# A change to a kernel

A Trainium2 kernel in raw Bass for eight cores. Each change is traced through the code before it is run; then its result is given, and at the end why.

## The inputs

From the reference program:

~~~python
D_MODEL = 2048
BATCH = 4
SEQ = 2048
DEPTH = 2
DEC_BATCH = 32
DEC_SEQ = 1
PAST_LEN = 16384
MIX_WIDTH = D_MODEL
ATTN_WIDTH = MIX_WIDTH // 2
GM_WIDTH = MIX_WIDTH - ATTN_WIDTH
HEAD_DIM = 64
N_HEADS = ATTN_WIDTH // HEAD_DIM
N_KV_HEADS = N_HEADS // 4
GQA_GROUP = N_HEADS // N_KV_HEADS
WINDOW = 128
ROPE_THETA = 10000.0
CHUNK = 128
GM_HEADS = 8
GM_HD = GM_WIDTH // GM_HEADS
D_FF = 11 * D_MODEL // 4
CONV_W = 3
KV_WIDTH = N_KV_HEADS * HEAD_DIM
IN_COLS = ATTN_WIDTH + 2 * KV_WIDTH + 2 * GM_WIDTH
EPS = 1e-6
NEG = -1e30
def setup_inputs(seed: int = 0) -> dict:
    key = jax.random.key(seed)
    ks = jax.random.split(key, 24)
    nrm = lambda k, shape, s: jax.random.normal(k, shape, dtype=jnp.float32) * s
    D = D_MODEL
    return {
        "x_prompt": nrm(ks[0], (BATCH, SEQ, D), 1.0),
        "x_sample": nrm(ks[1], (DEC_BATCH, DEC_SEQ, D), 1.0),
        "cache_k": nrm(ks[2], (DEPTH, DEC_BATCH, WINDOW, N_KV_HEADS, HEAD_DIM), 1.0),
        "cache_v": nrm(ks[3], (DEPTH, DEC_BATCH, WINDOW, N_KV_HEADS, HEAD_DIM), 1.0),
        "state_conv": nrm(ks[4], (DEPTH, DEC_BATCH, CONV_W - 1, D_FF), 1.0),
        "c_prompt": nrm(ks[5], (BATCH, D), 1.0),
        "c_sample": nrm(ks[6], (DEC_BATCH, D), 1.0),
        "w_ada": nrm(ks[7], (DEPTH, D, 6 * D), 0.3 * D ** -0.5),
        "b_ada": nrm(ks[8], (DEPTH, 6 * D), 0.02),
        "g_norm1": 1.0 + nrm(ks[9], (DEPTH, D), 0.02),
        "g_norm2": 1.0 + nrm(ks[10], (DEPTH, D), 0.02),
        "w_in": nrm(ks[11], (DEPTH, D, IN_COLS), D ** -0.5),
        "gm_gain": 1.0 + nrm(ks[12], (DEPTH, GM_WIDTH), 0.02),
        "gm_ws": nrm(ks[13], (DEPTH, GM_HEADS, CHUNK, CHUNK), CHUNK ** -0.5),
        "gm_bs": 1.0 + nrm(ks[14], (DEPTH, GM_HEADS, CHUNK), 0.02),
        "sinks": nrm(ks[15], (DEPTH, N_HEADS), 1.0),
        "w_out": nrm(ks[16], (DEPTH, MIX_WIDTH, D), MIX_WIDTH ** -0.5),
        "w_gate": nrm(ks[17], (DEPTH, D, D_FF), D ** -0.5),
        "w_up": nrm(ks[18], (DEPTH, D, D_FF), D ** -0.5),
        "conv_w": nrm(ks[19], (DEPTH, CONV_W, D_FF), CONV_W ** -0.5),
        "conv_b": nrm(ks[20], (DEPTH, D_FF), 0.02),
        "w_down": nrm(ks[21], (DEPTH, D_FF, D), D_FF ** -0.5),
        "g_final": 1.0 + nrm(ks[22], (D,), 0.02),
    }
~~~

## The kernel

This version passes the check below. Parts that the changes do not touch are left out, as marked.

~~~python
import contextlib
import numpy as np
import concourse.bass as bass
import concourse.mybir as mybir
from concourse.bass_utils import run_bass_kernel_spmd
F32 = mybir.dt.float32
BF16 = mybir.dt.bfloat16
AF = mybir.ActivationFunctionType
ALU = mybir.AluOpType
AX = mybir.AxisListType
D = 2048
NCH = 16
DFF = 5632
NFF = 44
SG = 4
C0 = 124
X0 = 252
PC = 1408
HW = PC - C0 + SG
XW = PC - X0 + SG
PAST = 16384
# ... lines 22 to 28 stand in the diff
    return list(zip(cut[:-1], cut[1:]))
TABLE = [("cT", 80), ("b", 192), ("g", 80), ("cw", 264), ("cb", 88), ("sk", 32), ("skr", 4), ("w00", 16), ("flag", 1),
# ... lines 31 to 45 left out
def slab_list():
    out = [("ada", 0, j) for j in FIRST]
# ... lines 48 to 62 stand in the diff
                out += [("dn", l, fc // 4 - 1, (fc % 4) // 2)]
            if l == 0:
                out += [("ada", 1, j) for j in ada_beside(fc)]
# ... lines 66 to 69 left out
SLABS = slab_list()
SLAB = {k: s for s, k in enumerate(SLABS)}
class Counts:
    def __init__(self, nc, es, noted):
        self.nc, self.es, self.noted = nc, es, noted
# ... lines 75 to 80 left out
    def up(self, name, key=None, by=1):
        sem = self.sem(name)
        self.n[name] += by
        self.now[name, key] = self.n[name]
        return sem, by
    def at(self, name, key=None):
        sem = self.sem(name)
# ... lines 88 to 99 stand in the diff
    return home, before
def emit(nc, es, noted):
    def din(name, shape):
        return nc.dram_tensor(name, list(shape), F32, kind="ExternalInput").ap()
    def dout(name, shape):
        return nc.dram_tensor(name, list(shape), F32, kind="ExternalOutput").ap()
    w_all = din("w_all", [len(SLABS), 128, 4096])
    x0_d = din("x0", [128, NCH, X0 - C0])
    x_d = din("x", [128, NCH, XW])
# ... lines 109 to 114 left out
    wsT_d = din("wsT", [2, 128, 8 * 128])
    gain_d = din("gain", [2, 1024])
# ... lines 117 to 121 left out
    gmvs_o = dout("gmvs", [2, SG, 1024])
    akeep_o = dout("akeep", [2, 128, NFF * 6])
# ... lines 124 to 134 stand in the diff
    table = sb("table_s", [128, TABW])
    tableb = sb("tableb_s", [128, TABBW], BF16)
# ... lines 137 to 141 left out
    eps = sb("eps", [128, 1])
    sacc = sb("sacc", [128, NCH, SG])
# ... lines 144 to 149 stand in the diff
    def tabb(name, a=0, b=None):
        o, w = TABB[name]
        return tableb[:, o + a:o + (w if b is None else b)]
    ident, ones, mean = tabb("ident"), tabb("ones"), tabb("mean")
    bank = [es.enter_context(nc.psum_tensor("P%d" % i, [128, 512], F32)) for i in range(8)]
# ... lines 155 to 157 left out
    busy = [("banks", None)] * 8
    at_bank = {}
    def nxt():
        b = turn[0]
        turn[0] = (b + 1) % around[0]
        return b
    home, before = slab_homes(noted)
    nth = [1 + home[:s].count(home[s]) for s in range(len(SLABS))]
    finished = [0]
    def done(s, name, key):
        T.now["order", s] = finished[0]
        T.now["done", s] = (name, key)
        finished[0] += 1
# ... lines 171 to 176 stand in the diff
    def slab(s, k):
        return ring[home[s]][:, :].rearrange("p (k n) -> p k n", k=k)
    hc = lambda g: g - C0
    xc = lambda g: g - X0
    def pe_ada(l, j):
        s = SLAB["ada", l, j]
        b = nxt()
        at_bank["ada", l, j] = b
        pe_slab(s)
        pe.wait_ge(*at(*busy[b]))
        v = slab(s, 16)
        for q in range(2):
            for c in range(NCH):
                ins = pe.matmul(bank[b][:, q * 8:q * 8 + 5], v[:, c, q * 128:(q + 1) * 128], scT[:, c, :], start=(c == 0),
                                stop=(c == NCH - 1))
        ins.then_inc(*up("ada_mm", (l, j)))
        done(s, "ada_mm", (l, j))
        busy[b] = ("ada_add", (l, j))
    def dve_ada(l, j):
        b = at_bank["ada", l, j]
        dve.wait_ge(*at("ada_mm", (l, j)))
        dve.tensor_tensor(out=modT[:, l, 2 * j:2 * j + 2, :],
                          in0=bank[b][:, 0:16].rearrange("p (q n) -> p q n", q=2)[:, :, 0:5],
                          in1=tab("b", l * 96 + 2 * j, l * 96 + 2 * j + 2).unsqueeze(2).to_broadcast([128, 2, 5]),
                          op=ALU.add).then_inc(*up("ada_add", (l, j)))
    def dve_gain(l, pi):
        off = 16 if pi == 0 else 64
# ... lines 204 to 229 left out
        for name, key in ready:
# ... lines 231 to 248 left out
        busy[q] = ("nrm_sqrt", (nm, n))
# ... lines 250 to 265 left out
        for name, key in h_free:
# ... lines 267 to 302 left out
        for name, key in h_free:
# ... lines 304 to 318 left out
    def prologue():
# ... lines 320 to 394 left out
        def pe_side():
            pe.wait_ge(*at("scT"))
            pe.wait_ge(*at("tableb_in"))
            around[0] = 4
            for k, j in enumerate(FIRST):
                pe_ada(0, j)
                if k < 4:
                    for n in range(nt):
                        pe_mean(nt * k + n)
            around[0] = 8
# ... lines 405 to 415 left out
        def dve_side():
            dve.memset(sacc[:, :, :], 0.0).then_inc(*up("banks"))
            dve.memset(eps[:, :], EPS).then_inc(*up("eps"))
            dve.wait_ge(*at("table_in"))
            dve.tensor_scalar(out=nsk[:, :], in0=tab("sk"), scalar1=-1.0, scalar2=None, op0=ALU.mult).then_inc(*up("nsk", 0))
            dve.tensor_scalar(out=nskr[:, :], in0=tab("skr"), scalar1=-1.0, scalar2=None, op0=ALU.mult).then_inc(
                *up("nsk", 1))
            for j in FIRST[:FREE]:
                dve_ada(0, j)
            for n in range(nt):
                norm_dve_root(nm, n)
            for k in range(8):
                for j in FIRST[max(2 * k, FREE):2 * k + 2]:
                    dve_ada(0, j)
                dve_pair(k)
        def pool_side():
            pool.dma_start(out=tableb[:, :], in_=tableb_d).then_inc(*up("tableb_in", None, 16))
# ... lines 433 to 438 stand in the diff
        kb0, qb0, o0 = L["kb"], L["qb"], L["o0"]
        qh = 128 * qb0 - 4
        NK = 11 - kb0
        kvs = list(range(kb0, 11)) + ["small"]
        qs = list(range(qb0, 11)) + ["small"]
        nq = len(qs)
        WX = PC + SG - o0
        offs = [0]
        def mem(name, shape, dt=F32):
            size = int(np.prod(shape[1:])) * (4 if dt == F32 else 2)
            t = place("%s_%d" % (name, l), offs[0], shape, dt)
            offs[0] += -(-size // 32) * 32
            return t
# ... lines 452 to 455 left out
        kb = [mem("kb%d" % i, [128, 128], BF16) for i in range(2)]
# ... lines 457 to 471 left out
        o_out = offs[0]
        PT = [mem("PT%d" % i, [128, 8, 128], BF16) for i in range(2)]
# ... lines 474 to 481 stand in the diff
            if b != "small":
                return b - 1
            return 10 + l + (1 if kind == "q" else 0)
        def rows(b):
            return 8 if b == "small" else 128
        def pe_kv(p, n):
# ... lines 488 to 494 left out
            pe.wait_ge(*at(*busy[q]))
# ... lines 496 to 536 left out
        def pe_qtr(p, n):
# ... lines 538 to 541 left out
            src = qb[n % 2]
# ... lines 543 to 612 left out
        def pe_values(p, n):
# ... lines 614 to 630 left out
            else:
                pe.wait_ge(*at("p_T", (l, p, n, 0)))
                pe.wait_ge(*at("p_Td", (l, p, n, 1)))
                for i in range(2):
                    for par in range(2):
                        for kc in range(2):
                            ins = pe.matmul(bank[q][64 * par:64 * par + 64, i * 256:(i + 1) * 256],
                                            V[:, qs[n] - 1 - kb0 + kc, i * 64:(i + 1) * 64],
                                            PT[i][:, par * 4 + kc * 2:par * 4 + kc * 2 + 2, :], start=(kc == 0),
# ... lines 640 to 645 stand in the diff
                pe_slab(SLAB["kv", l, p])
                for t in range(len(kvs) + 1):
# ... lines 648 to 653 left out
                for t in range(nq + 4):
                    if t < nq:
                        pe_q(p, t)
                    if 0 <= t - 2 < nq:
# ... lines 658 to 663 stand in the diff
                        pe_ada(0, ada[8 * p + t - 1][2])
                    if 0 <= t - 2 < nq:
                        pe_scores(p, t - 2)
            around[0] = 8
        def act_exp(p, n):
            if qs[n] == "small":
# ... lines 670 to 672 left out
                act.activation(out=Ps[:, :], in_=bank[q][0:64, 0:136], func=AF.Exp, bias=s[0:64, 1, 0:1], scale=0.125,
                               accum_out=s[0:64, 3, 0:1]).then_inc(*up("exp", (l, p, n, 1)))
# ... lines 675 to 715 left out
        def act_o(p, n):
# ... lines 717 to 719 left out
            src = bank[q][:, 0:512].rearrange("p (c n) -> p c n", c=4)
            if b == "small":
                src = bank[q][:, 0:32].rearrange("p (c n) -> p c n", c=4)
# ... lines 723 to 726 left out
            else:
                act.activation(out=actA[:, 4 * p:4 * p + 4, ac(128 * b):ac(128 * b) + 128], in_=src,
                               func=AF.Copy).then_inc(*up("o_T", (l, p, n)))
        def act_kv(p, n):
# ... lines 731 to 735 left out
            if b in (10, "small"):
                f = vf if b == 10 else vs_
                act.activation(out=f[0:R, :], in_=bank[q][0:R, 128:256], func=AF.Copy).then_inc(*up("v_f32", (l, p, n)))
            act.activation(out=dst, in_=bank[q][0:R, 128:256], func=AF.Copy).then_inc(*up("v_copy", (l, p, n)))
        def act_kT(p, n):
# ... lines 741 to 743 left out
            act.wait_ge(*at("k_tr", (l, p, n)))
# ... lines 745 to 750 stand in the diff
            for p in range(2):
                if p:
                    act.wait_ge(*at("pv_mm", (l, p - 1, nq - 1)))
# ... lines 754 to 759 left out
                for t in range(nq + 4):
                    if 0 <= t - 3 < nq:
                        act_exp(p, t - 3)
                    if 0 <= t - 2 < nq:
# ... lines 764 to 769 stand in the diff
            x = src.rearrange("p (h a f) -> p h a f", h=nh, a=2)
            cb = tab("cos", ri * 32, ri * 32 + 32)[0:R, :].unsqueeze(1).to_broadcast([R, 2 * nh, 32])
# ... lines 772 to 778 left out
            dve.tensor_tensor(out=b[:, :, 1, :], in0=x[:, :, 0, :], in1=sn, op=ALU.mult).then_inc(*up("rope_t", key))
            dve.wait_ge(*at("rope_t", key))
            return dve.tensor_tensor(out=dst, in0=a, in1=tb[0:R, 0:64 * nh], op=ALU.add)
        def dve_small_h():
            dve.wait_ge(*at("h_act", (nm, len(TILES[nm]) - 1, 3)))
# ... lines 784 to 829 left out
        def dve_small_q(p):
            n = nq - 1
            q = at_bank["qtr", p, n]
            src = bankb[q][0:64, 0:64].rearrange("p (i r) -> p i r", i=2)
# ... lines 834 to 897 left out
        def dve_pT(p, n):
# ... lines 899 to 902 left out
            if n:
                dve.wait_ge(*at("pv_mm", (l, p, n - 1)))
            else:
# ... lines 906 to 911 stand in the diff
            dve.memset(Qz[:, :, :], 0.0).then_inc(*up("Qz_zero", l))
            for p in range(2):
# ... lines 914 to 917 left out
                for t in range(nq + 4):
# ... lines 919 to 926 left out
                    if 0 <= t - 3 < nq:
# ... lines 928 to 936 stand in the diff
                elif l:
                    pool.wait_ge(*at("down_mm", (0, 10, 15, 2)))
                    pool.wait_ge(*at("keep_out", 0))
                pool.dma_start(out=cK[:, :, :].rearrange("p k n -> p (k n)"), in_=ckT_d[l, p]).then_inc(
                    *up("cache_in", (l, p, 0), 16))
                pool.dma_start(out=cV[:, :, :].rearrange("p k n -> p (k n)"), in_=cv_d[l, p]).then_inc(
                    *up("cache_in", (l, p), 16))
# ... lines 944 to 949 stand in the diff
                sp.wait_ge(*at("k_f32", (l, p, n10)))
                sp.dma_start(out=kwin_o[l, :, cols], in_=kf[:, :]).then_inc(*up("kv_out", (l, p, 0), 16))
                sp.wait_ge(*at("v_f32", (l, p, n10)))
                sp.dma_start(out=vwin_o[l, :, cols], in_=vf[:, :]).then_inc(*up("kv_out", (l, p, 1), 16))
                sp.wait_ge(*at("k_f32", (l, p, nsm)))
                sp.dma_start(out=kws_o[l, :, 127, cols], in_=ks_[4:8, :]).then_inc(*up("kv_out", (l, p, 2), 16))
# ... lines 956 to 962 stand in the diff
        dve.wait_ge(*at(*wait))
        ins = dve.scalar_tensor_tensor(out=xT[:, m, xc(a):xc(a) + p], in0=bank[b][:, 0:p],
                                       scalar=modT[:, l, gate + m, 0:1], in1=xT[:, m, xc(a):xc(a) + p], op0=ALU.mult,
                                       op1=ALU.add)
        if z == PC + SG:
            ins = dve.tensor_copy(out=sacc[:, m, :], in_=bank[b][:, p:w])
        ins.then_inc(*up(*mark))
    def dve_samples(l, gate, wait, key):
        dve.wait_ge(*at(*wait))
        dve.tensor_tensor(out=sacc[:, :, :], in0=sacc[:, :, :], in1=modT[:, l, gate:gate + 16, 1:5], op=ALU.mult).then_inc(
            *up("x_s1", key))
        dve.wait_ge(*at("x_s1", key))
        dve.tensor_tensor(out=xT[:, :, xc(PC):xc(PC) + SG], in0=xT[:, :, xc(PC):xc(PC) + SG], in1=sacc[:, :, :],
                          op=ALU.add).then_inc(*up("x_s2", key))
    def pe_out(l, kind, act_of, order, tiles, extra):
        seen = []
        o0 = LAYER[l]["o0"]
        for n, (j, ti) in enumerate(order):
# ... lines 981 to 986 left out
            for mi in range(4):
# ... lines 988 to 990 left out
                pe.wait_ge(*at(*busy[b]))
# ... lines 992 to 994 left out
                ins.then_inc(*up("out_mm", (l, kind, m, ti)))
# ... lines 996 to 1064 stand in the diff
                pe_slab(s)
            v = slab(s, 16)
            for ti, (a, z) in enumerate(tiles):
                q = nxt()
                at_bank["u", h, ti] = q
                pe.wait_ge(*at(*busy[q]))
                for c in range(NCH):
                    ins = pe.matmul(bank[q][:, 0:z - a], v[:, c, (h % 2) * 128:(h % 2) * 128 + 128], hT[:, c, hc(a):hc(z)],
                                    start=(c == 0), stop=(c == NCH - 1))
# ... lines 1074 to 1081 stand in the diff
                at_bank["sg", h, x] = q
                pe.wait_ge(*at(*busy[q]))
# ... lines 1084 to 1180 stand in the diff
            for h in range(8):
# ... lines 1182 to 1204 stand in the diff
            for n in [NG - 1, NG - 2] + list(range(NG - 2)):
                b = groups[n]
# ... lines 1207 to 1211 left out
                else:
                    ins = dve.scalar_tensor_tensor(out=Gall[:, :, n, :], in0=Gall[:, :, n, :], scalar=rstd[:, n, 1:2],
                                                   in1=gain[:, :].rearrange("p (h c) -> p h c", h=8), op0=ALU.mult,
# ... lines 1215 to 1243 stand in the diff
                    norm_dve_root(nm2, ti - 1)
                    norm_dve_apply(nm2, ti - 1, [("u_mm", (l, 7, 2))])
# ... lines 1246 to 1269 stand in the diff
        f0 = L["f0"]
        fw = lambda g: g - f0
        tiles = pairs(L["fcut"])
# ... lines 1273 to 1306 left out
        def pe_side():
            for fc in range(NFF):
# ... lines 1309 to 1311 left out
                dn = downs(fc)
# ... lines 1313 to 1385 left out
            dve_into_x(l, 80, m, at_bank["dn", g, m, ti], *tiles[ti], ("down_mm", (l, g, m, ti)),
                       ("down_add", (l, g, m, ti)))
# ... lines 1388 to 1474 left out
        def pool_side():
            for key in SLABS[SLAB["gu", l, 0]:SLAB["dn", l, 10, 1] + 1]:
                pool_slab(SLAB[key])
        def sp_side():
# ... lines 1479 to 1482 left out
            sp.dma_start(out=skeep_o[l], in_=st[:, 1, :, :].rearrange("p f s -> p (f s)")).then_inc(
                *up("keep_out", (l, 0), 16))
            for k in range(4):
                sp.dma_start(out=kws_o[l, k, 0:127, :], in_=cache_k[l, k, 1:128, :]).then_inc(*up("keep_out", (l, 1, k), 16))
                sp.dma_start(out=vws_o[l, k, 0:127, :], in_=cache_v[l, k, 1:128, :]).then_inc(*up("keep_out", (l, 2, k), 16))
            sp.wait_ge(*at("akeep", (l, NFF - 1)))
            sp.dma_start(out=akeep_o[l], in_=akeep[:, :, :].rearrange("p f s -> p (f s)")).then_inc(*up("keep_out", l, 16))
            if l == 1:
                for n, (a, z) in enumerate(tiles):
                    for c4 in range(4):
                        sp.wait_ge(*at("fin_y", (n, c4)))
                        sp.dma_start(out=y_o[:, 4 * c4:4 * c4 + 4, a - f0:z - f0],
                                     in_=xT[:, 4 * c4:4 * c4 + 4, xc(a):xc(z)]).then_inc(*up("y_out", (n, c4), 16))
                sp.wait_ge(*at("y_out", (2, 3)))
                sp.wait_ge(*at("keep_out", 1))
# ... lines 1498 to 1510 stand in the diff
    first = bass.Bass("TRN2", target_bir_lowering=False)
    with contextlib.ExitStack() as es:
        noted = emit(first, es, None)
# ... lines 1514 to 1524 left out
def _slab(key, w):
    kind, l = key[0], key[1]
# ... lines 1527 to 1558 left out
    for s, key in enumerate(SLABS):
# ... lines 1560 to 1580 left out
    def putb(name, a, rows=128):
# ... lines 1582 to 1601 left out
        bi, half = ci // 2, ci % 2
# ... lines 1603 to 1643 left out
    R = res.results
# ... lines 1645 to 1653 left out
        bi, half = ci // 2, ci % 2
# ... lines 1655 to 1671 left out
~~~

## The check

Each version is built for the chip and then run in the instruction-level simulator with its race detector on. The run must end, and the outputs must be finite and agree with the reference within bounds. A version can fail by a data race, a semaphore race, a deadlock, NaN or inf, wrong values, a read of memory that it has not written, or a refusal by the build. The simulator fills memory that was never written with NaN and refuses most reads of bytes that still belong to an earlier tile.

## Change 1, to the kernel above

~~~diff
--- before.py
+++ after.py
@@ -22,7 +22,9 @@
 EPS = 1e-6
 NEG = -1e30
 NS = 4
+FAR = 2
 REGION = 48000
+AWAY = 3
 LAYER = [dict(kb=1, qb=2, o0=252, n0=252, f0=254, cut=[252, 639, 1026, 1412], fcut=[254, 639, 1026, 1412]),
          dict(kb=2, qb=3, o0=382, n0=382, f0=384, cut=[382, 727, 1070, 1412], fcut=[384, 727, 1070, 1412])]
 def pairs(cut):
@@ -48,15 +50,13 @@
     for l in range(2):
         rest = [("ada", 0, j) for j in range(16, 48)] if l == 0 else []
         for p in range(2):
-            out += [("kv", l, p), ("q", l, p, 0), ("q", l, p, 1)]
+            out += [("kv", l, p), ("q", l, p, 0), ("q", l, p, 1), ("gv", l, p, 0), ("gv", l, p, 1)]
             out += rest[8 * p:8 * p + 8]
-        out += [("oa", l, j) for j in range(4)]
-        for ps in range(2):
-            out += [("gv", l, ps, 0), ("gv", l, ps, 1)]
-            out += rest[16 + 4 * ps:20 + 4 * ps]
         for i in range(4):
-            out += [("u", l, i)] + rest[24 + 2 * i:26 + 2 * i]
-        out += [("og", l, j) for j in range(4)]
+            out += [("u", l, i)] + rest[16 + i:17 + i]
+        for j in range(4):
+            out += [("oa", l, j)] + rest[20 + 2 * j:22 + 2 * j]
+        out += [("og", l, j) for j in range(4)] + rest[28:32]
         for fc in range(NFF):
             out += [("gu", l, fc)]
             if fc >= 4 and fc % 2 == 0:
@@ -88,12 +88,21 @@
         return sem, (self.noted[name, key] if self.noted is not None else 1)
 def slab_homes(noted):
     home, before = [], []
-    inside = [None] * NS
-    for s in range(len(SLABS)):
+    inside = [None] * (NS + 2 * FAR)
+    for s, key in enumerate(SLABS):
+        l, homes = key[1], range(NS)
+        if key in [("gu", 0, 0), ("gu", 1, 0)]:
+            inside[NS:NS + FAR] = [s] * FAR
+        elif key in [("kv", 0, 0), ("kv", 1, 0)]:
+            inside[NS + FAR:] = [s] * FAR
+        elif SLAB["gu", l, 2] <= s < SLAB["dn", l, 10, 0]:
+            homes = range(NS + FAR)
+        elif SLAB["kv", l, 0] < s < SLAB["u", l, 0]:
+            homes = list(range(NS)) + [NS + FAR, NS + FAR + 1]
         if noted is None:
             q = s % NS
         else:
-            q = min(range(NS), key=lambda i: -1 if inside[i] is None else noted["order", inside[i]])
+            q = min(homes, key=lambda i: -1 if inside[i] is None else noted["order", inside[i]])
         home.append(q)
         before.append(inside[q])
         inside[q] = s
@@ -124,11 +133,13 @@
     skeep_o = dout("skeep", [2, 128, NFF * 4])
     kws_o = dout("kws", [2, 4, 128, 256])
     vws_o = dout("vws", [2, 4, 128, 256])
+    x_keep = nc.dram_tensor("x_keep", [128, NCH - AWAY, XW], F32, kind="Internal").ap()
     T = Counts(nc, es, noted)
     up, at = T.up, T.at
     pe, act, dve, pool, sp = nc.tensor, nc.scalar, nc.vector, nc.gpsimd, nc.sync
     def sb(name, shape, dt=F32):
         return es.enter_context(nc.sbuf_tensor(name, list(shape), dt))
+    x_at = -(-nc.sbuf_base // 32) * 32
     xT = sb("xT", [128, NCH, XW])
     hT = sb("hT", [128, NCH, HW], BF16)
     ring = [sb("ring%d" % i, [128, 4096], BF16) for i in range(NS)]
@@ -144,6 +155,12 @@
     stage0 = -(-nc.sbuf_base // 32) * 32
     def place(name, off, shape, dt=F32):
         return nc.alloc_sbuf_tensor_at(name, list(shape), dt, offset=stage0 + off)
+    ring += [place("far%d" % i, 22432 + 8192 * i, [128, 4096], BF16) for i in range(FAR)]
+    def place_away(name, off, shape, dt=F32):
+        size = int(np.prod(shape[1:])) * (4 if dt == F32 else 2)
+        assert off + size <= (NCH - AWAY) * XW * 4
+        return nc.alloc_sbuf_tensor_at(name, list(shape), dt, offset=x_at + AWAY * XW * 4 + off)
+    ring += [place_away("away%d" % i, 8192 * i, [128, 4096], BF16) for i in range(FAR)]
     def tab(name, a=0, b=None):
         o, w = TAB[name]
         return table[:, o + a:o + (w if b is None else b)]
@@ -171,6 +188,8 @@
     def pool_slab(s):
         if before[s] is not None:
             pool.wait_ge(*(at(*noted["done", before[s]]) if noted is not None else at("ada_mm", 0)))
+        if home[s] >= NS + FAR and before[s] == SLAB["kv", 1, 0]:
+            pool.wait_ge(*at("x_kept", 2))
         pool.dma_start(out=ring[home[s]][:, :], in_=w_all[s]).then_inc(T.sem("slab%d_in" % home[s]), 16)
     def pe_slab(s):
         pe.wait_ge(T.sem("slab%d_in" % home[s]), 16 * nth[s])
@@ -433,6 +452,31 @@
             for j in FIRST:
                 pool_slab(SLAB["ada", 0, j])
         sp_side(), pe_side(), act_side(), dve_side(), pool_side()
+    ACTA = 29440
+    def mixing_memory(l):
+        groups = list(range(LAYER[l]["kb"], 11)) + ["s"]
+        NG = len(groups)
+        off = [8192 * FAR]
+        def mem(name, shape, dt=F32):
+            size = int(np.prod(shape[1:])) * (4 if dt == F32 else 2)
+            t = place_away("%s_%d" % (name, l), off[0], shape, dt)
+            off[0] += -(-size // 32) * 32
+            return t
+        M = dict(groups=groups, NG=NG, ggf=mem("ggf", [128, 1024]), ggs=mem("ggs", [SG, 1024]), gain=mem("gain_t", [128, 1024]),
+                 wraw=mem("wraw", [128, 8, 128]))
+        M["rows"] = off[0] // (4 * XW)
+        M.update(wm=mem("wm", [128, 8, 128], BF16), junk=mem("junk", [128, 512], BF16), ssq=mem("ssq", [128, NG, 2]),
+                 rstd=mem("rstd", [128, NG, 2]), wsd=mem("wsd", [SG, 8, SG], BF16),
+                 Gall=mem("Gall", [128, 8, NG, 128], BF16))
+        def gelu(ps, n):
+            b = groups[n]
+            if b == "s":
+                return M["ggs"][0:SG, ps * 512:ps * 512 + 512]
+            if b == 10:
+                return M["ggf"][:, ps * 512:ps * 512 + 512]
+            return M["Gall"][:, 4 * ps:4 * ps + 4, n, :]
+        M["gelu"] = gelu
+        return M
     def attention(l):
         nm = (l, 0)
         L = LAYER[l]
@@ -474,8 +518,10 @@
         offs[0], o_end = o_out, offs[0]
         kf, ks_, vf, vs_ = [mem("st_" + c, [128, 128]) for c in ("kf", "ks", "vf", "vs")]
         offs[0] = o_end
-        actA = mem("actA", [128, 8, WX], BF16)
-        assert offs[0] <= REGION, offs[0]
+        assert offs[0] <= ACTA, offs[0]
+        actA = place("actA_%d" % l, ACTA, [128, 8, WX], BF16)
+        M = mixing_memory(l)
+        NG = M["NG"]
         ac = lambda g: g - o0
         ada = [("ada", 0, j) for j in range(16, 32)] if l == 0 else []
         def rope_index(kind, b):
@@ -640,6 +686,25 @@
                                             stop=(kc == 1))
             ins.then_inc(*up("pv_mm", (l, p, n)))
             busy[q] = ("o_T", (l, p, n))
+        def pe_gv(ps, n):
+            b = M["groups"][n]
+            R = SG if b == "s" else 128
+            q = nxt()
+            at_bank["gv", ps, n] = q
+            pe.wait_ge(*at(*busy[q]))
+            g0 = hc(PC) if b == "s" else hc(128 * b)
+            for half in range(2):
+                s = SLAB["gv", l, ps, half]
+                if n == 0:
+                    pe_slab(s)
+                v = slab(s, 8)
+                for c in range(8):
+                    ins = pe.matmul(bank[q][0:R, :], hT[:, 8 * half + c, g0:g0 + R], v[:, c, :],
+                                    start=(half == 0 and c == 0), stop=(half == 1 and c == 7))
+                if n == NG - 1:
+                    done(s, "gv_mm", (l, ps, n))
+            ins.then_inc(*up("gv_mm", (l, ps, n)))
+            busy[q] = ("gv_gelu", (l, ps, n))
         def pe_side():
             around[0], turn[0] = 6, 0
             for p in range(2):
@@ -658,6 +723,8 @@
                         pe_qtr(p, t - 2)
                     if 0 <= t - 4 < nq:
                         pe_values(p, t - 4)
+                    if 0 <= t - 3 < NG:
+                        pe_gv(p, t - 3)
                     if 0 <= t - 3 < nq:
                         pe_ptr(p, t - 3)
                     if ada and 1 <= t <= 8:
@@ -745,6 +812,15 @@
             dst = ksm[:, :, :] if b == "small" else KT[:, :, (b - kb0) * 128:(b - kb0 + 1) * 128]
             act.activation(out=dst, in_=bankb[q][:, 0:256].rearrange("p (i n) -> p i n", i=2)[:, :, 0:R],
                            func=AF.Copy).then_inc(*up("k_T", (l, p, n)))
+        def act_gelu(ps, n):
+            R = SG if M["groups"][n] == "s" else 128
+            act.wait_ge(*at("gv_mm", (l, ps, n)))
+            if l and n == ps == 0:
+                act.wait_ge(*at("x_kept", 2))
+            src = bank[at_bank["gv", ps, n]][0:R, :]
+            if M["groups"][n] not in (10, "s"):
+                src = src.rearrange("p (h c) -> p h c", h=4)
+            act.activation(out=M["gelu"](ps, n), in_=src, func=AF.Gelu_apprx_tanh).then_inc(*up("gv_gelu", (l, ps, n)))
         def act_side():
             if l:
                 act.wait_ge(*at("keep_out", 0))
@@ -764,6 +840,8 @@
                         act_qT(p, t - 2)
                     if 0 <= t - 4 < nq:
                         act_o(p, t - 4)
+                    if 0 <= t - 3 < NG:
+                        act_gelu(p, t - 3)
                     if 0 <= t - 3 < nq:
                         act_pT(p, t - 3)
         def dve_rope(key, src, dst, nh, R, ri):
@@ -906,6 +984,20 @@
                 dve.wait_ge(*at("kv_out", (l, p)))
             dve.tensor_copy(out=PT[1][:, :, :].rearrange("p c n -> p (c n)"), in_=bankb[q][:, :]).then_inc(
                 *up("p_Td", (l, p, n, 1)))
+        def dve_gv(ps, n):
+            b = M["groups"][n]
+            R = SG if b == "s" else 128
+            g = M["gelu"](ps, n)
+            flat = b in (10, "s")
+            dve.wait_ge(*at("gv_gelu", (l, ps, n)))
+            if n == ps == 0:
+                dve.memset(M["ssq"][:, :, :], 0.0).then_inc(*up("gv_zero", l))
+                dve.wait_ge(*at("gv_zero", l))
+            else:
+                dve.wait_ge(*at("gv_ssq", (l, ps, n - 1) if n else (l, ps - 1, NG - 1)))
+            o = M["junk"][0:R, :] if flat else M["junk"][0:R, :].rearrange("p (h c) -> p h c", h=4)
+            dve.scalar_tensor_tensor(out=o, in0=g, scalar=1.0, in1=g, op0=ALU.mult, op1=ALU.mult,
+                                     accum_out=M["ssq"][0:R, n, ps:ps + 1]).then_inc(*up("gv_ssq", (l, ps, n)))
         def dve_side():
             if l:
                 dve.wait_ge(*at("keep_out", 0))
@@ -928,9 +1020,11 @@
                         dve_pT(p, t - 3)
                     if ada and 1 <= t <= 8:
                         dve_ada(0, ada[8 * p + t - 1][2])
+                    if 0 <= t - 3 < NG:
+                        dve_gv(p, t - 3)
         def pool_side():
             for p in range(2):
-                for key in [("kv", l, p), ("q", l, p, 0), ("q", l, p, 1)]:
+                for key in [("kv", l, p), ("q", l, p, 0), ("q", l, p, 1), ("gv", l, p, 0), ("gv", l, p, 1)]:
                     pool_slab(SLAB[key])
                 if p:
                     pool.wait_ge(*at("pv_mm", (l, p - 1, nq - 1)))
@@ -944,6 +1038,9 @@
                 for key in ada[8 * p:8 * p + 8]:
                     pool_slab(SLAB[key])
         def sp_side():
+            sp.wait_ge(*(at("x_kept", 2) if l else at("h_small", 0)))
+            sp.dma_start(out=M["wraw"][:, :, :].rearrange("p h n -> p (h n)"), in_=wsT_d[l]).then_inc(*up("gm_in", (l, 0), 16))
+            sp.dma_start(out=M["gain"][:, :], in_=gain_d[l:l + 1, :].to_broadcast([128, 1024])).then_inc(*up("gm_in", l, 16))
             for p in range(2):
                 n10, nsm = len(kvs) - 2, len(kvs) - 1
                 cols = slice(128 * p, 128 * p + 128)
@@ -956,7 +1053,7 @@
                 sp.wait_ge(*at("v_f32", (l, p, nsm)))
                 sp.dma_start(out=vws_o[l, :, 127, cols], in_=vs_[4:8, :]).then_inc(*up("kv_out", (l, p), 16))
         pe_side(), act_side(), dve_side(), pool_side(), sp_side()
-        return actA, qs
+        return actA, qs, M
     def dve_into_x(l, gate, m, b, a, z, wait, mark):
         w = z - a
         p = w - SG if z == PC + SG else w
@@ -996,69 +1093,25 @@
                 busy[b] = ("out_add", (l, kind, m, ti))
             done(s, "out_mm", (l, kind, m, ti))
             extra(n)
-    def out_attention(l, actA, nq):
-        tiles = pairs(LAYER[l]["cut"])
-        order = [(j, ti) for j in range(4) for ti in range(3)]
-        def pe_side():
-            for p in range(2):
-                pe.wait_ge(*at("o_T", (l, p, nq - 1)))
-            pe_out(l, "oa", lambda k, a, z: actA[:, k, a:z], order, tiles, lambda n: None)
-        def dve_side():
-            dve.wait_ge(*at("ada_add", (l, 23)))
-            dve.wait_ge(*at("ada_add", (l, 16)))
-            if l == 1:
-                dve.wait_ge(*at("h_act", ((1, 0), 2, 3)))
-            for j, ti in order:
-                for mi in range(4):
-                    m = 4 * j + mi
-                    dve_into_x(l, 32, m, at_bank["oa", m, ti], *tiles[ti], ("out_mm", (l, "oa", m, ti)),
-                               ("out_add", (l, "oa", m, ti)))
-            dve_samples(l, 32, ("out_add", (l, "oa", 15, 2)), (l, "oa"))
-        def pool_side():
-            for j in range(4):
-                pool_slab(SLAB["oa", l, j])
-        pe_side(), dve_side(), pool_side()
-    def gated_mlp(l, nm2):
+    def gated_mlp(l, nm2, actA, nq, M):
         L = LAYER[l]
         gb0, qb0, o0 = L["kb"], L["qb"], L["o0"]
         nh = 128 * qb0 - o0
-        groups = list(range(gb0, 11)) + ["s"]
-        NG = len(groups)
+        groups, NG = M["groups"], M["NG"]
         WX = PC + SG - o0
         ac = lambda g: g - o0
         tiles = pairs(L["cut"])
         ada = [("ada", 0, j) for j in range(32, 48)] if l == 0 else []
-        chunk = -(-2 * WX // 32) * 32
-        head = NG * 256
-        Gall = place("Gall_%d" % l, 2 * chunk, [128, 8, NG, 128], BF16)
-        A = [place("A%d_%d" % (h, l), chunk * h if h < 2 else 2 * chunk + head * (h - 2), [128, WX], BF16)
-             for h in range(8)]
-        off = [2 * chunk + head * 8]
-        def mem(name, shape, dt=F32):
-            size = int(np.prod(shape[1:])) * (4 if dt == F32 else 2)
-            t = place("%s_%d" % (name, l), off[0], shape, dt)
-            off[0] += -(-size // 32) * 32
-            return t
-        wm = mem("wm", [128, 8, 128], BF16)
-        gain = mem("gain_t", [128, 1024])
-        ggf = mem("ggf", [128, 1024])
-        ggs = mem("ggs", [SG, 1024])
-        wraw = place("wraw_%d" % l, off[0] - 8192, [128, 8, 128])
-        junk = mem("junk", [128, 512], BF16)
-        ssq = mem("ssq", [128, NG, 2])
-        rstd = mem("rstd", [128, NG, 2])
-        wsd = mem("wsd", [SG, 8, SG], BF16)
-        assert off[0] <= REGION
+        A = [place("A%d_%d" % (h, l), 2 * WX * h, [128, WX], BF16) for h in range(8)]
+        wm, gain, ggf, ggs, wraw, ssq, rstd, wsd, Gall = (M[k] for k in ("wm", "gain", "ggf", "ggs", "wraw", "ssq", "rstd",
+                                                                       "wsd", "Gall"))
+        AHEAD = 3
+        rows = AWAY + M["rows"]
         banks_s = [list(range(qb0, qb0 + 4)), list(range(qb0 + 4, qb0 + 8)), list(range(qb0 + 8, 11))]
+        order_a = [(j, ti) for j in range(4) for ti in range(3)]
+        order_g = [(j, ti) for ti in range(3) for j in range(4)]
         def grows(b):
             return SG if b == "s" else 128
-        def gelu_to(ps, n):
-            b = groups[n]
-            if b == "s":
-                return ggs[0:SG, ps * 512:ps * 512 + 512]
-            if b == 10:
-                return ggf[:, ps * 512:ps * 512 + 512]
-            return Gall[:, 4 * ps:4 * ps + 4, n, :]
         def pe_u(h):
             s = SLAB["u", l, h // 2]
             if h % 2 == 0:
@@ -1074,8 +1127,8 @@
                 ins.then_inc(*up("u_mm", (l, h, ti)))
                 busy[q] = ("u_gelu", (l, h, ti))
             done(s, "u_mm", (l, h, 2))
-            if ada:
-                pe_ada(0, ada[8 + h][2])
+            if ada and h % 2:
+                pe_ada(0, ada[h // 2][2])
         def pe_spatial(h):
             for x, blocks in enumerate(banks_s):
                 q = nxt()
@@ -1084,97 +1137,85 @@
                 for k, b in enumerate(blocks):
                     o = bank[q][:, k * 128:(k + 1) * 128]
                     pe.matmul(o, sel(h), tabb("bs", l * 128, l * 128 + 128)[0:8, :], start=True, stop=False)
-                    ins = pe.matmul(o, Gall[:, h, b - gb0, :], wm[:, h, :], start=False, stop=True)
+                    ins = pe.matmul(o, M["Gall"][:, h, b - gb0, :], M["wm"][:, h, :], start=False, stop=True)
                 if x == 2:
                     o = bank[q][:, 256:256 + nh]
                     pe.matmul(o, sel(h), tabb("bs", l * 128 + 128 - nh, l * 128 + 128)[0:8, :], start=True, stop=False)
-                    pe.matmul(o, Gall[:, h, 0, :], wm[:, h, 128 - nh:128], start=False, stop=True)
+                    pe.matmul(o, M["Gall"][:, h, 0, :], M["wm"][:, h, 128 - nh:128], start=False, stop=True)
                     o = bank[q][:, 264:264 + SG]
                     pe.matmul(o, sel(h), tabb("bs", l * 128, l * 128 + 1)[0:8, :].to_broadcast([8, SG]), start=True,
                               stop=False)
-                    ins = pe.matmul(o, Gall[0:SG, h, NG - 1, :], wsd[:, h, :], start=False, stop=True)
+                    ins = pe.matmul(o, M["Gall"][0:SG, h, NG - 1, :], M["wsd"][:, h, :], start=False, stop=True)
                 ins.then_inc(*up("sg_mm", (l, h, x)))
                 busy[q] = ("sg_gate", (l, h, x))
         def pe_side():
-            for ps in range(2):
-                for n, b in enumerate(groups):
-                    R = grows(b)
-                    q = nxt()
-                    at_bank["gv", ps, n] = q
-                    pe.wait_ge(*at(*busy[q]))
-                    g0 = hc(PC) if b == "s" else hc(128 * b)
-                    for half in range(2):
-                        s = SLAB["gv", l, ps, half]
-                        if n == 0:
-                            pe_slab(s)
-                        v = slab(s, 8)
-                        for c in range(8):
-                            ins = pe.matmul(bank[q][0:R, :], hT[:, 8 * half + c, g0:g0 + R], v[:, c, :],
-                                            start=(half == 0 and c == 0), stop=(half == 1 and c == 7))
-                        if n == NG - 1:
-                            done(s, "gv_mm", (l, ps, n))
-                    ins.then_inc(*up("gv_mm", (l, ps, n)))
-                    busy[q] = ("gv_gelu", (l, ps, n))
-                    if ada and n % 2 == 1 and n < 8:
-                        pe_ada(0, ada[4 * ps + n // 2][2])
-            for h in range(9):
-                if h < 8:
-                    pe_u(h)
-                if h == 1:
+            for t in range(8 + AHEAD):
+                if t < 8:
+                    pe_u(t)
+                if t == AHEAD:
                     pe.wait_ge(*at("gv_norm", (l, NG - 3)))
                     pe.wait_ge(*at("gv_cast", (l, NG - 2)))
                     pe.wait_ge(*at("wsd", l))
                     pe.wait_ge(*at("wm", l))
-                if h:
-                    pe_spatial(h - 1)
-            pe.wait_ge(*at("sg_gate", (l, 7, 2)))
-            order = [(j, ti) for ti in range(3) for j in range(4)]
-            def beside(n):
+                if t >= AHEAD:
+                    pe_spatial(t - AHEAD)
+            def beside_a(n):
+                if ada and n % 3 == 2:
+                    for k in range(2):
+                        pe_ada(0, ada[4 + 2 * (n // 3) + k][2])
+            def beside_g(n):
+                if ada and n < 4:
+                    pe_ada(0, ada[12 + n][2])
                 if n == 7:
                     norm_pe(nm2, 0)
-            pe_out(l, "og", lambda k, a, z: A[k][:, a:z], order, tiles, beside)
+            for p in range(2):
+                pe.wait_ge(*at("o_T", (l, p, nq - 1)))
+            pe_out(l, "oa", lambda k, a, z: actA[:, k, a:z], order_a, tiles, beside_a)
+            pe.wait_ge(*at("sg_gate", (l, 7, 2)))
+            pe_out(l, "og", lambda k, a, z: A[k][:, a:z], order_g, tiles, beside_g)
             norm_pe(nm2, 1)
             norm_pe(nm2, 2)
         def sel(h):
             return ident[0:8, h:h + 1].to_broadcast([8, 128])
         def act_side():
-            for ps in range(2):
-                for n, b in enumerate(groups):
-                    R = grows(b)
-                    q = at_bank["gv", ps, n]
-                    act.wait_ge(*at("gv_mm", (l, ps, n)))
-                    if ps == 0 and b == 10:
-                        act.wait_ge(*at("wm", l))
-                    g = gelu_to(ps, n)
-                    src = bank[q][0:R, :]
-                    if b not in (10, "s"):
-                        src = src.rearrange("p (h c) -> p h c", h=4)
-                    act.activation(out=g, in_=src, func=AF.Gelu_apprx_tanh).then_inc(*up("gv_gelu", (l, ps, n)))
             act.wait_ge(*at("gv_sum", l))
             act.activation(out=rstd[:, :, 1], in_=rstd[:, :, 0], func=AF.Sqrt, bias=eps[:, 0:1],
                            scale=1.0 / 1024).then_inc(*up("gv_sqrt", l))
-            for n in (NG - 1, NG - 2):
-                R = grows(groups[n])
-                act.wait_ge(*at("gv_norm", (l, n)))
-                f = ggf if groups[n] == 10 else ggs
-                act.activation(out=Gall[0:R, :, n, :], in_=f[0:R, :].rearrange("p (h c) -> p h c", h=8),
-                               func=AF.Copy).then_inc(*up("gv_cast", (l, n)))
             for h in range(8):
+                if h == 1:
+                    for n in (NG - 1, NG - 2):
+                        R = grows(groups[n])
+                        act.wait_ge(*at("gv_norm", (l, n)))
+                        f = ggf if groups[n] == 10 else ggs
+                        act.activation(out=Gall[0:R, :, n, :], in_=f[0:R, :].rearrange("p (h c) -> p h c", h=8),
+                                       func=AF.Copy).then_inc(*up("gv_cast", (l, n)))
                 for ti, (a, z) in enumerate(tiles):
                     act.wait_ge(*at("u_mm", (l, h, ti)))
-                    if h >= 2 and ti == 0:
-                        act.wait_ge(*at("sg_mm", (l, h - 2, 2)))
-                    elif ti == 0:
-                        act.wait_ge(*at("out_mm", (l, "oa", 15, 2)))
+                    if h == ti == 0:
+                        act.wait_ge(*at("pv_mm", (l, 1, nq - 1)))
                     act.activation(out=A[h][:, ac(a):ac(z)], in_=bank[at_bank["u", h, ti]][:, 0:z - a],
                                    func=AF.Gelu_apprx_tanh).then_inc(*up("u_gelu", (l, h, ti)))
             for n in range(3):
-                ready = [("out_add", (l, "og", 15, n))] + ([("x_s2", (l, "og"))] if n == 2 else [("gm_out", (l, NG - 2))])
+                ready = [("out_add", (l, "og", 15, n))] + ([("x_s2", (l, "og"))] if n == 2 else [])
                 norm_act_stats(nm2, n, ready)
                 norm_act_root(nm2, n)
                 norm_act_apply(nm2, n, [("u_mm", (l, 7, 2))] if n == 0 else [])
+        def dve_gate(h):
+            for x, blocks in enumerate(banks_s):
+                q = at_bank["sg", h, x]
+                dve.wait_ge(*at("sg_mm", (l, h, x)))
+                dve.wait_ge(*at("u_gelu", (l, h, 2)))
+                if blocks:
+                    c0, c1 = ac(128 * blocks[0]), ac(128 * blocks[-1] + 128)
+                    ins = dve.tensor_tensor(out=A[h][:, c0:c1], in0=bank[q][:, 0:c1 - c0], in1=A[h][:, c0:c1], op=ALU.mult)
+                if x == 2:
+                    dve.tensor_tensor(out=A[h][:, 0:nh], in0=bank[q][:, 256:256 + nh], in1=A[h][:, 0:nh], op=ALU.mult)
+                    ins = dve.tensor_tensor(out=A[h][:, ac(PC):ac(PC) + SG], in0=bank[q][:, 264:264 + SG],
+                                            in1=A[h][:, ac(PC):ac(PC) + SG], op=ALU.mult)
+                ins.then_inc(*up("sg_gate", (l, h, x)))
         def dve_side():
-            m = 0
+            dve.wait_ge(*at("gv_ssq", (l, 1, NG - 1)))
+            dve.tensor_tensor(out=rstd[:, :, 0], in0=ssq[:, :, 0], in1=ssq[:, :, 1], op=ALU.add).then_inc(*up("gv_sum", l))
             dve.wait_ge(*at("gm_in", l))
             dve.tensor_tensor(out=wm[:, :, :], in0=wraw[:, :, :], in1=tabb("tri").unsqueeze(1).to_broadcast([128, 8, 128]),
                               op=ALU.mult).then_inc(*up("wm", l))
@@ -1182,23 +1223,6 @@
                 ins = dve.tensor_scalar(out=wsd[:, h, :], in0=ident[0:SG, 0:SG],
                                         scalar1=tab("w00", l * 8 + h, l * 8 + h + 1)[0:SG, :], scalar2=None, op0=ALU.mult)
             ins.then_inc(*up("wsd", l))
-            dve.memset(ssq[:, :, :], 0.0).then_inc(*up("gv_zero", l))
-            dve.wait_ge(*at("gv_zero", l))
-            for ps in range(2):
-                for n, b in enumerate(groups):
-                    R = grows(b)
-                    g = gelu_to(ps, n)
-                    flat = b in (10, "s")
-                    dve.wait_ge(*at("gv_gelu", (l, ps, n)))
-                    o = junk[0:R, :] if flat else junk[0:R, :].rearrange("p (h c) -> p h c", h=4)
-                    if n or ps:
-                        dve.wait_ge(*at("gv_ssq", (l, ps, n - 1) if n else (l, ps - 1, NG - 1)))
-                    dve.scalar_tensor_tensor(out=o, in0=g, scalar=1.0, in1=g, op0=ALU.mult, op1=ALU.mult,
-                                             accum_out=ssq[0:R, n, ps:ps + 1]).then_inc(*up("gv_ssq", (l, ps, n)))
-                    if ada and n % 2 == 1 and n < 8:
-                        dve_ada(0, ada[4 * ps + n // 2][2])
-            dve.wait_ge(*at("gv_ssq", (l, 1, NG - 1)))
-            dve.tensor_tensor(out=rstd[:, :, 0], in0=ssq[:, :, 0], in1=ssq[:, :, 1], op=ALU.add).then_inc(*up("gv_sum", l))
             dve.wait_ge(*at("gv_sqrt", l))
             dve.reciprocal(out=rstd[:, :, 1], in_=rstd[:, :, 1]).then_inc(*up("gv_rstd", l))
             dve.wait_ge(*at("gv_rstd", l))
@@ -1215,29 +1239,34 @@
                                                    op1=ALU.mult)
                 ins.then_inc(*up("gv_norm", (l, n)))
             if ada:
-                dve_ada(0, ada[8][2])
+                dve_ada(0, ada[0][2])
             for h in range(8):
-                if ada and h < 7:
-                    dve_ada(0, ada[9 + h][2])
-                for x, blocks in enumerate(banks_s):
-                    q = at_bank["sg", h, x]
-                    dve.wait_ge(*at("sg_mm", (l, h, x)))
-                    dve.wait_ge(*at("u_gelu", (l, h, 2)))
-                    if blocks:
-                        c0, c1 = ac(128 * blocks[0]), ac(128 * blocks[-1] + 128)
-                        ins = dve.tensor_tensor(out=A[h][:, c0:c1], in0=bank[q][:, 0:c1 - c0], in1=A[h][:, c0:c1],
-                                                op=ALU.mult)
-                    if x == 2:
-                        dve.tensor_tensor(out=A[h][:, 0:nh], in0=bank[q][:, 256:256 + nh], in1=A[h][:, 0:nh], op=ALU.mult)
-                        ins = dve.tensor_tensor(out=A[h][:, ac(PC):ac(PC) + SG], in0=bank[q][:, 264:264 + SG],
-                                                in1=A[h][:, ac(PC):ac(PC) + SG], op=ALU.mult)
-                    ins.then_inc(*up("sg_gate", (l, h, x)))
+                if ada and h % 2 == 0 and h // 2 + 1 < 4:
+                    dve_ada(0, ada[h // 2 + 1][2])
+                dve_gate(h)
+            if l == 0:
+                dve.wait_ge(*at("ada_add", (l, 23)))
+            else:
+                dve.wait_ge(*at("h_act", ((1, 0), 2, 3)))
+            for n, (j, ti) in enumerate(order_a):
+                for mi in range(4):
+                    m = 4 * j + mi
+                    if ti == 0 and m in (AWAY, rows):
+                        dve.wait_ge(*at("x_back%d" % (m > AWAY), l))
+                    dve_into_x(l, 32, m, at_bank["oa", m, ti], *tiles[ti], ("out_mm", (l, "oa", m, ti)),
+                               ("out_add", (l, "oa", m, ti)))
+                if ada and n % 3 == 2:
+                    for k in range(2):
+                        dve_ada(0, ada[4 + 2 * (n // 3) + k][2])
+            dve_samples(l, 32, ("out_add", (l, "oa", 15, 2)), (l, "oa"))
             dve_gain(l, 1)
             dve.wait_ge(*at("x_s2", (l, "oa")))
             for ti in range(3):
                 for m in range(16):
                     dve_into_x(l, 32, m, at_bank["og", m, ti], *tiles[ti], ("out_mm", (l, "og", m, ti)),
                                ("out_add", (l, "og", m, ti)))
+                    if ada and ti == 0 and m % 4 == 3:
+                        dve_ada(0, ada[12 + m // 4][2])
                 if ti == 2:
                     dve_samples(l, 32, ("out_add", (l, "og", 15, 2)), (l, "og"))
                 if ti:
@@ -1246,24 +1275,22 @@
             norm_dve_root(nm2, 2)
             norm_dve_apply(nm2, 2, [])
         def pool_side():
-            for ps in range(2):
-                for half in range(2):
-                    pool_slab(SLAB["gv", l, ps, half])
-                for key in ada[4 * ps:4 * ps + 4]:
-                    pool_slab(SLAB[key])
-            for i in range(4):
-                pool_slab(SLAB["u", l, i])
-                for key in ada[8 + 2 * i:10 + 2 * i]:
-                    pool_slab(SLAB[key])
-            for j in range(4):
-                pool_slab(SLAB["og", l, j])
+            for key in SLABS[SLAB["u", l, 0]:SLAB["gu", l, 0]]:
+                pool_slab(SLAB[key])
         def sp_side():
-            sp.wait_ge(*at("out_mm", (l, "oa", 15, 2)))
-            sp.dma_start(out=wraw[:, :, :].rearrange("p h n -> p (h n)"), in_=wsT_d[l]).then_inc(*up("gm_in", (l, 0), 16))
-            sp.dma_start(out=gain[:, :], in_=gain_d[l:l + 1, :].to_broadcast([128, 1024])).then_inc(*up("gm_in", l, 16))
             for n, f, o in ((NG - 1, ggs, gmvs_o), (NG - 2, ggf, gmv_o)):
                 sp.wait_ge(*at("gv_norm", (l, n)))
                 sp.dma_start(out=o[l], in_=f[:, :]).then_inc(*up("gm_out", (l, n), 16))
+            sp.wait_ge(*at("gm_out", (l, NG - 2)))
+            sp.wait_ge(*at("gv_cast", (l, NG - 2)))
+            sp.wait_ge(*at("gv_norm", (l, NG - 3)))
+            sp.wait_ge(*at("u_mm", (l, 0, 0)))
+            for m, end, done_by in ((AWAY, rows, None), (rows, NCH, ("sg_mm", (l, 7, 2)))):
+                if done_by:
+                    sp.wait_ge(*at(*done_by))
+                src = x_keep[:, m - AWAY:end - AWAY, xc(o0):XW] if l else x_d[:, m:end, :]
+                sp.dma_start(out=xT[:, m:end, xc(o0):XW] if l else xT[:, m:end, :], in_=src).then_inc(
+                    *up("x_back%d" % (m > AWAY), l, 16))
         pe_side(), act_side(), dve_side(), pool_side(), sp_side()
     def channel_mlp(l, nm2, nm_next):
         L = LAYER[l]
@@ -1498,13 +1525,16 @@
                 sp.wait_ge(*at("kv_out", (1, 1)))
                 sp.wait_ge(*at("gm_out", (1, 8)))
             else:
-                sp.wait_ge(*at("down_mm", (0, 10, 15, 2)))
+                for ti, (a, z) in enumerate(tiles):
+                    a = max(a, LAYER[1]["o0"])
+                    sp.wait_ge(*at("x_s2", (l, "dn", 10)) if ti == 2 else at("down_add", (l, 10, 15, ti)))
+                    sp.dma_start(out=x_keep[:, :, xc(a):xc(z)], in_=xT[:, AWAY:NCH, xc(a):xc(z)]).then_inc(
+                        *up("x_kept", ti, 16))
         pe_side(), act_side(), dve_side(), pool_side(), sp_side()
     prologue()
     for l in range(2):
-        actA, qs = attention(l)
-        out_attention(l, actA, len(qs))
-        gated_mlp(l, (l, 1))
+        actA, qs, M = attention(l)
+        gated_mlp(l, (l, 1), actA, len(qs), M)
         channel_mlp(l, (l, 1), (l + 1, 0))
     return T.now
 def build():
~~~

### Trace

**1. Hunks, in order.**
- Constants: `FAR = 2`, `AWAY = 3`.
- `slab_list`: `gv` moves beside `kv`/`q`, `u` moves before `oa`, and the `ada` slabs are redistributed.
- `slab_homes`: eight ring homes, with marker occupants for far and away homes.
- `emit` buffers: DRAM `x_keep`, the base `x_at`, two `far` rings in the stage, and two `away` rings inside `xT` rows 3 to 15.
- `pool_slab`: an extra `x_kept` wait.
- `mixing_memory`: `ggf`, `ggs`, `gain`, `wraw`, `wm`, `junk`, `ssq`, `rstd`, `wsd`, `Gall`, all over `xT` rows 3 and up.
- `attention`: `actA` fixed at 29440; `pe_gv`, `act_gelu` and `dve_gv` join the loops; `sp_side` loads `wraw` and `gain` first.
- `out_attention` is folded into `gated_mlp`; `A` gets eight plain slots; SP restores `xT` through `x_back0` and `x_back1`.
- `channel_mlp(0)` SP saves `xT` to `x_keep` under `x_kept`.

**2. Space.** `XW` = 1408-252+4 = 1160, so one `xT` row is 4640 bytes and 13 rows are 60320. From 16384, `ggf`, `ggs`, `gain` and `wraw` take 4096 each: `ggf` 16384, `ggs` 20480, `gain` 24576, `wraw` 28672 to 32768. `M["rows"]` = 32768 // 4640 = 7, so `rows` = 10. Then `wm` ends at 34816 and `junk` at 35840; `ssq` and `rstd` take 96 each, `wsd` 64, and `Gall` for NG = 11 takes 22528. The end is 58624, within 60320. In the stage, layer 0 has WX = 1160, so `actA` is 18560 bytes and 29440+18560 = 48000 = `REGION` exactly. The old assert held with that same `actA` last, so `offs[0] <= ACTA` holds for layer 0. Layer 1 has smaller NK and nq. `A` ends at 18560, below `actA`. Space fits.

**3. Loop lengths.** Layer 0 has nq = 10, so t runs 0 to 13 and `t - 3` reaches 10 = NG-1. Layer 1 has nq = 9 and NG = 10; t reaches 12 and `t - 3` reaches 9. Every `gv` group is issued on PE, ACT and DVE, and `gv_mm` for n = NG-1 marks the slabs done.

**4. Does Pool starve PE?** Pool issues kv, q0, q1, gv0, gv1, the caches, then eight `ada` slabs, matching `SLABS`. While the two `q` and two `gv` slabs are held, two of the six allowed homes remain for `ada` turnover. At p = 1 the `pv_mm` of p = 0 comes from PE work whose slabs are already issued. No cycle appears.

**5. Layer 0 reuse of `xT`.** The away homes have `before` = `kv(0,0)`, whose matmuls consume `hT`. SP waits `at("h_small", 0)`, and `dve_small_h` first waits `h_act` of the last tile. ACT's gelu waits `gv_mm`, which PE issues after its kv loop. The body of `h_small` is left out, but its opening wait covers the last ACT read of `x`.

**6. `x_back` in layer 0.** The first copy covers rows 3 to 9, offsets 0 to 32480. It waits `gm_out` NG-2. `Counts` makes one cumulative semaphore, so that value is 32, and 32 cannot be reached until both output DMAs have given all 16. `gv_cast` NG-2 covers ACT's reads of `ggf` and `ggs`. `gv_norm` NG-3 is the last in DVE's order and covers `gain` and the earlier `wraw` read. `u_mm (l, 0, 0)` follows every away slab on PE. The second copy waits `sg_mm (l, 7, 2)`, the last read of `Gall`, `wm` and `wsd`. DVE waits `x_back0` at m = 3 and `x_back1` at m = 10. These are closed.

**7. `A` over the attention buffers.** The first `u` gelu waits `pv_mm (l, 1, nq - 1)`. The staging buffers that share PT's bytes were already released by the `kv_out` wait in `dve_pT`. `actA` lies above `A`, so dropping the old `out_mm` wait costs nothing.

**8. Layer 1 reuse of `xT`: who has finished reading it?** Three agents write those rows.
- Pool: `before` is `kv(1,0)`, so it waits that slab's matmuls, and also `x_kept` 2. Both the norm and the save are covered.
- ACT: it waits `gv_mm`, and additionally `x_kept` 2. Covered in the same way.
- SP: `sp.wait_ge(*(at("x_kept", 2) if l else at("h_small", 0)))`, then the `wraw` and `gain` DMAs. For l = 1 there is no `h_small` or `h_act` wait at all.

**9. Does `x_kept` 2 imply that the norm is done?** The save of tile 2 starts after `at("x_s2", (l, "dn", 10))`, the last write of layer 0 to the sample columns. Norm (1,0) of tile 2 must also read `xT` after that same `x_s2`, because the sample rows feed `hT`. That ACT reads `xT` there is confirmed by the retained DVE wait before updating `x`: `dve.wait_ge(*at("h_act", ((1, 0), 2, 3)))`. So `x_s2` releases two independent readers, the SP save DMA and the norm. Completion of the DMA says nothing about ACT's reads. The Trainium skill's architecture page states that engines are independent processors, synchronised only through semaphores.

**10. Could an earlier SP wait cover it?** The tail of `channel_mlp(0)` `sp_side` is printed: `keep_out` issues, then the three `x_kept` waits and DMAs. Next on SP comes the printed head of attention's `sp_side`. None of these waits depends on `h_act ((1,0), 2, ·)`. The removed `down_mm` wait would not cover it either.

**11. Do the bytes really meet?** `gain` at 24576 is 1376 bytes into row 3+5 = 8, so it covers columns 344 to 1159 of row 8 and 0 to 207 of row 9. `wraw` covers row 9 from column 208, plus 72 columns of row 10. Tile 2 of norm (1,0) is 1026 to 1412, or `xT` columns 774 to 1159. Rows 8 and 9 are therefore read by the norm and written by SP at identical bytes, sample columns included. This is write-after-read with no edge. If the DMA lands early, `hT` would also be wrong, but the missing order exists on every schedule.

**12. Remaining places.** The `far` homes wait on `gu(l,0)`, issued on PE after `og`; the channel memory they lie beside is left out, so nothing is claimed. `x_keep` is read in layer 1 only after SP itself waited `x_kept` 2. `gv` banks come from the `around[0] = 6` rotation and wait on `busy`.

**13. Weighing.** Sizes, slab order and the layer 0 hand-over hold. The layer 1 loads of `wraw` and `gain` are unordered with norm (1,0)'s reads of `xT` rows 8 and 9. The race detector should report that before any output is compared.

Verdict before the run: it fails with a data race (chance of passing: 8 in 100).

### Result

The version was refused by the build.

~~~text
AssertionError: SBUF tensor A1_0_5903 offset=183664 not aligned to 32
  line 1543, in build: noted = emit(first, es, None)
  line 1537, in emit: gated_mlp(l, (l, 1), actA, len(qs), M)
  line 1105, in gated_mlp: A = [place("A%d_%d" % (h, l), 2 * WX * h, [128, WX], BF16) for h in range(8)]
  line 157, in place: return nc.alloc_sbuf_tensor_at(name, list(shape), dt, offset=stage0 + off)
~~~

## Trying a fix

The message refuses `A1_0`, the tensor for h = 1 of layer 0, at offset 183664. `WX` is 1408+4-252 = 1160, so `2 * WX * h` gives 2320, which is 72.5 times 32; `stage0` is 183664-2320 = 181344, a multiple of 32. The change replaced the rounded `chunk` by the bare product. Layer 1 has the same slip: 2*1030 = 2060. The stride must be rounded up. The other new bases, 22432, 29440 and 3*4640, are multiples of 32. Two later faults stand in printed lines. Steps 8 to 11 found the layer 1 SP loads unordered with the norm; `gv_mm` follows all `kv` matmuls and covers it. Also, `og` slabs 0 to 3 fill all four homes until ti = 2, while `beside_g` needs four `ada` slabs at ti = 0: Pool and PE wait on each other. Using those slabs at ti = 2 breaks that cycle.

~~~diff
--- before.py
+++ after.py
@@ -1039,4 +1039,5 @@
                     pool_slab(SLAB[key])
         def sp_side():
+            sp.wait_ge(*at("gv_mm", (l, 0, 0)))
             sp.wait_ge(*(at("x_kept", 2) if l else at("h_small", 0)))
             sp.dma_start(out=M["wraw"][:, :, :].rearrange("p h n -> p (h n)"), in_=wsT_d[l]).then_inc(*up("gm_in", (l, 0), 16))
@@ -1103,5 +1104,5 @@
         tiles = pairs(L["cut"])
         ada = [("ada", 0, j) for j in range(32, 48)] if l == 0 else []
-        A = [place("A%d_%d" % (h, l), 2 * WX * h, [128, WX], BF16) for h in range(8)]
+        A = [place("A%d_%d" % (h, l), -(-2 * WX // 32) * 32 * h, [128, WX], BF16) for h in range(8)]
         wm, gain, ggf, ggs, wraw, ssq, rstd, wsd, Gall = (M[k] for k in ("wm", "gain", "ggf", "ggs", "wraw", "ssq", "rstd",
                                                                        "wsd", "Gall"))
@@ -1165,6 +1166,6 @@
                         pe_ada(0, ada[4 + 2 * (n // 3) + k][2])
             def beside_g(n):
-                if ada and n < 4:
-                    pe_ada(0, ada[12 + n][2])
+                if ada and n >= 8:
+                    pe_ada(0, ada[4 + n][2])
                 if n == 7:
                     norm_pe(nm2, 0)
@@ -1266,5 +1267,5 @@
                     dve_into_x(l, 32, m, at_bank["og", m, ti], *tiles[ti], ("out_mm", (l, "og", m, ti)),
                                ("out_add", (l, "og", m, ti)))
-                    if ada and ti == 0 and m % 4 == 3:
+                    if ada and ti == 2 and m % 4 == 3:
                         dve_ada(0, ada[12 + m // 4][2])
                 if ti == 2:
~~~

The stride becomes 2336 in layer 0 and 2080 in layer 1, so `A` ends at 18688, below the far rings at 22432 and `actA` at 29440. The SP wait needs only PE work that does not wait on SP's later stores. PE and DVE both take the last four `ada` slabs after n = 8 to 11, when `og` homes fall free. The left-out channel memory beside the far rings and the left-out norm waits remain the main risk. Chance of passing: 62 in 100.

The patched version passed the check.

The run confirms that the build accepts the placement and that the check passes (the patched version was not run on a chip). The stride cures the fault for the build. The other hunks were not tested alone. "`gv_mm` follows all `kv` matmuls" is too wide: `gv_mm` (l, 0, 0) follows those of p = 0, and that they follow the norm rests on left-out lines. The norm's reads of `xT` stand in left-out lines too, so "Two later faults stand in printed lines" is too strong for the race. In layer 0 this wait joins `h_small`, likely more order than needed. The last four `ada` slabs lose their place beside ti = 0.

## Why change 1 failed

The rule, as the message puts it for this kernel's `place`, is that a tensor placed by hand in SBUF starts at a multiple of 32. It comes from the build's allocator; the Trainium skill's SBUF page asks only for element-size alignment, 2 bytes for bf16. Before the change, the rounded `chunk` and `head = NG * 256`, itself a multiple of 32, kept every `A` start on the grid.

No run showed a second fault, because the build stopped before any instruction was simulated.

On a chip. The build refuses this version, so no program exists and nothing reaches a chip.

The trace in hindsight. Step 2 went wrong, and step 13 repeated its conclusion with "Sizes, slab order and the layer 0 hand-over hold". Step 2 summed the extent of `A` and concluded "Space fits", without testing each slot's start. The printed code shows the convention: `mem`, `stage0` and `x_at` all round up to 32, and so did the removed `chunk`. Step 7 compared `A` with `actA` only for overlap; what it states of that is true.

Step 4 followed the slab order only through attention. It did not reach the `og` slabs, where `SLABS` puts four `ada` slabs behind four `og` slabs that are held until ti = 2, while `beside_g` asks for the first of them at n = 0. By the printed lines that is a cycle, but no run reached it.

The race forecast in steps 8 to 13 was not tested either, since the build stopped first. Step 8's "Three agents write those rows" leaves out DVE, which writes `ssq` and `junk` there in `dve_gv`; it first waits `gv_gelu`, so those writes follow ACT's waits. The patched version adds a wait for that gap, and its pass does not show that the gap was real. Step 13 ranked the race first although a build assertion comes before any simulation.

To carry over. When a change replaces a rounded stride with a raw size in hand-placed SBUF tensors, divide each offset by the alignment that the surrounding placement code rounds to, as well as summing the total.
